# A change to a kernel

A Trainium2 kernel in Tile. Each change is traced through the code before it is run; then its result is given, and at the end why.

## The inputs

From the reference program:

~~~python
D_MODEL = 1024
BATCH = 1
SEQ = 512
DEPTH = 4
N_MIXERS = 3
D_FF = 4 * D_MODEL
Q_BLOCK = 128
ROPE_BASE = 10000.0
EPS = 1e-6
NEG_INF = -1e30
MLA_HEADS = 8
MLA_Q_RANK = 256
MLA_KV_RANK = 128
MLA_NOPE = 128
MLA_ROPE = 64
MLA_V = 128
SB_HEADS = 16
SB_HEAD_DIM = D_MODEL // SB_HEADS
RET_HEADS = 4
RET_KEY_DIM = D_MODEL // RET_HEADS
RET_VAL_DIM = 2 * D_MODEL // RET_HEADS
RET_CHUNK = 128
N_MLA_LAYERS = (DEPTH + 2) // 3
N_SB_LAYERS = (DEPTH + 1) // 3
N_RET_LAYERS = DEPTH // 3
DEPTH_2 = 1
HEAD_DIM = 64
ROPE_DIMS = HEAD_DIM // 4
ROPE_THETA = 500000.0
NORM_EPS = 1e-6
NEG_INF_2 = -1e30
NSA_HEADS = 8
NSA_KV_GROUPS = 2
NSA_Q_PER_KV = NSA_HEADS // NSA_KV_GROUPS
CMP_BLOCK = 32
CMP_STRIDE = 16
CMP_HIDDEN = 256
SLC_BLOCK = 64
SLC_TOPN = 16
FORCE_SCORE = 1e3
WIN = 512
NSA_QBLOCK = 64
DIL_PATTERNS = ((128, 1), (512, 4), (2048, 16))
DIL_GROUPS = len(DIL_PATTERNS)
DIL_HEADS_PER_GROUP = 4
DIL_WIDTH = DIL_HEADS_PER_GROUP * HEAD_DIM
DIL_BLOCK = 128
def setup_inputs(seed=0):
    out = dict(first_inputs(seed))
    for name, value in second_inputs(seed + 1).items():
        if name != "x":
            out[name + "_2"] = value
    return out
def setup_inputs(seed=0):
    import zlib
    import numpy as np
    out = dict(_drawn_inputs(seed))
    spreads = {}
    factors = {'mla_q_norm': 4.087,
     'ret_gn_g': 2.841,
     'norm1_g_2': 5.163,
     'nsa_q_norm_2': 8.0,
     'nsa_k_norm_2': 8.0,
     'cmp_pe_k_2': 8.0,
     'cmp_pe_v_2': 7.553,
     'dil_q_norm_2': 8.0,
     'dil_k_norm_2': 8.0,
     'norm2_g_2': 13.544}
    for name, (base, spread) in spreads.items():
        noise = np.random.default_rng([zlib.crc32(name.encode()), seed]).standard_normal(out[name].shape)
        drawn = base * np.exp(spread * noise) if base else spread * noise
        out[name] = __import__('jax').numpy.asarray(drawn.astype(out[name].dtype))
    for name, factor in factors.items():
        out[name] = (out[name] * factor).astype(out[name].dtype)
    return out
~~~

## The kernel

This version passes the check below. Parts that the changes do not touch are left out, as marked.

~~~python
import math
import numpy as np
import concourse.bass as bass
import concourse.tile as tile
from concourse import mybir
F32 = mybir.dt.float32
F32R = mybir.dt.float32r
BF = mybir.dt.bfloat16
I32 = mybir.dt.int32
U32 = mybir.dt.uint32
AF = mybir.ActivationFunctionType
OP = mybir.AluOpType
AX = mybir.AxisListType
PSUM = bass.MemoryType.PSUM
# ... lines 15 to 20 stand in the diff
TWO_PI_2 = float(np.frombuffer(np.uint32(np.float32(2 * math.pi - 6.28125).view(np.uint32) & 0xFFFFF000).tobytes(), np.float32)[0])
TWO_PI_3 = 2 * math.pi - TWO_PI_1 - TWO_PI_2
MAGIC = 12582912.0
def f32(t):
    return t.bitcast(F32)
def weave(*lists):
    items = []
    for li, l in enumerate(lists):
        for k, f in enumerate(l):
            items.append(((k + 0.5) / len(l), li, k, f))
    for it in sorted(items, key=lambda z: z[:3]):
        it[3]()
# ... lines 33 to 40 left out
class Net:
    def __init__(self, tc, a, out, upto=99):
# ... lines 43 to 45 left out
        self.sct = ["hnat"]
    def mm3(self, out, l, r, start, stop):
        mm = self.nc.tensor.matmul
# ... lines 49 to 54 stand in the diff
            nc.scalar.activation(hi, src, AF.Copy)
        else:
            nc.vector.tensor_copy(hi, src)
        if lo_eng == "dve":
            nc.vector.tensor_sub(lo, src, f32(hi))
        else:
            nc.gpsimd.tensor_sub(lo, src, f32(hi))
# ... lines 62 to 64 left out
            return self.g.tile([128, 1024], F32, tag="mod", bufs=4, name="ug")
        if self.wide and self.sn % 10 in (2, 5, 8):
            return self.g.tile([128, 1024], F32, tag="y", bufs=4, name="uy")
        return self.g.tile([128, 1024], F32, tag="wst", bufs=3, name="wst")
    def wload(self, src, k, n, lo_eng="pool", x=None):
        nc = self.nc
        st = self.stage()
        nc.sync.dma_start(st[:, : k * n], src)
        if x is None:
            self.wn += 1
            x = self.wn % (3 + self.wxn) >= 3
        pool, bufs = (self.wx, self.wxn) if x and self.wxn else (self.g, 3)
        th, tl = ("whi", "wlo") if pool is self.g or self.wtag is None else (self.wtag, self.wtag)
        hi = pool.tile([128, 1024], F32R, tag=th, bufs=bufs if th != tl else 3, name="whi")
        lo = pool.tile([128, 1024], F32R, tag=tl, bufs=bufs if th != tl else 3, name="wlo")
        self.split(hi[:, : k * n], lo[:, : k * n], st[:, : k * n], "act", lo_eng)
        v = lambda t: t[:, : k * n].rearrange("p (k n) -> p k n", k=k)
        return v(hi), v(lo)
    def rstd(self, parts, n, d):
        e = self.nc.vector
        sm = self.g.tile([128, 4, 8], F32, tag="rs", bufs=4, name="rs")
# ... lines 86 to 92 left out
        for _ in range(3):
# ... lines 94 to 100 left out
    def small(self, shape, tag, bufs=4, dt=F32):
        return self.g.tile(shape, dt, tag=tag, bufs=bufs, name=tag)
    def sumsq(self, src, acc, n=1024):
# ... lines 104 to 106 left out
        return self.pp.tile([128, 512], F32, tag="ps", bufs=2, name="ps")
    def tp(self):
        return self.pp.tile([128, 512], F32, tag="tp", bufs=2, name="tp")
    def row_bank(self):
        self.rn += 1
        return self.ps() if self.rn % 2 else self.tp()
    def acc(self):
        return self.pp.tile([128, 512], F32, tag="acc", bufs=4, name="acc")
    def transpose_into(self, src_blocks, hi, lo, bank=None):
        nc = self.nc
        p = self.acc() if bank is None else bank
        n = len(src_blocks)
        for j, s in enumerate(src_blocks):
            nc.tensor.transpose(p[:, j * 128 : (j + 1) * 128], s, self.ident)
        pv = p[:, : n * 128]
        if len(hi.shape) == 3:
            pv = pv.rearrange("p (n c) -> p n c", n=n)
        self.split(hi, lo, pv)
    def setup(self):
        nc, g, a = self.nc, self.g, self.a
        ident = g.tile([128, 128], F32, tag="ident", bufs=1, name="ident")
        nc.sync.dma_start(ident, a["ident"])
        self.ident = ident
        self.identb = g.tile([128, 128], BF, tag="identb", bufs=1, name="identb")
# ... lines 131 to 133 left out
        c = g.tile([128, 1024], F32, tag="hnat", bufs=2, name="c")[:, :8]
# ... lines 135 to 147 left out
        m = g.tile([128, 1024], F32, tag="hnat", bufs=2, name="mtmp")[:, :256].rearrange("p (m c) -> p m c", m=2)
# ... lines 149 to 153 left out
        cs = self.g.tile([128, 1024], F32, tag="mod", bufs=4, name="cs")
        cos, sin = cs[:, :512], cs[:, 512:]
        ia = self.g.tile([128, 1024], F32, tag="hnat", bufs=2, name="ia")
        kr = self.g.tile([128, 1024], F32, tag="hnat", bufs=2, name="kr")
# ... lines 158 to 162 left out
        for t, off, add in ((cos, 0.25, math.pi / 2), (sin, 0.0, 0.0)):
# ... lines 164 to 174 left out
    def ada(self, i, m, first=None):
# ... lines 176 to 179 left out
            row = pool.tile([1, 2, 1024], F32, tag="row", bufs=2, name="row")
# ... lines 181 to 191 left out
            out = g.tile([128, 1024], F32, tag="mod", bufs=4, name="mod")
# ... lines 193 to 201 left out
        acc = g.tile([128, 1024], F32, tag="adacc", bufs=1, name="adacc")
        for k in range(8):
            st = g.tile([128, 1024], F32, tag="wst", bufs=3, name="wst")
# ... lines 205 to 209 left out
        b = g.tile([128, 1024], F32, tag="hnat", bufs=2, name="adb")
        nc.sync.dma_start(b, a["ada_b"][i, m : m + 1, :].to_broadcast([128, 1024]))
        out = g.tile([128, 1024], F32, tag="mod", bufs=4, name="mod")
        gi = {1: 0, 2: 1, 4: 2, 5: 3}.get(m)
        if gi is not None:
            ng = g.tile([128, 1024], F32, tag="ng", bufs=1, name="ng")
# ... lines 216 to 222 left out
        elif m in (2, 5):
# ... lines 224 to 234 left out
            h = self.g.tile([128, 1024], F32, tag="hnat", bufs=2, name="hnat")
# ... lines 236 to 240 left out
        sl = slice(t * 128, t * 128 + 128)
# ... lines 242 to 255 left out
    def mm_nat(self, lhs, unit, nk, evac, tail=8, lo_eng="pool", unit_k=2):
# ... lines 257 to 287 left out
                gl = p.tile([128, 512], F32R, tag="gl", bufs=8, name="gl")
# ... lines 289 to 312 left out
            def mm2(c):
                def lhs(k, t):
                    gh, gl = gs[c * FT + k]
                    sl = slice(t * 128, t * 128 + 128)
                    return gh[:, sl], gl[:, sl]
                def unit(half, u):
                    return a["w2"][i, half, c * (FT // 2) + u]
                def evac(t, half, ps):
                    sl = slice(half * 512, half * 512 + 512)
                    if c == 0:
                        nc.scalar.activation(y[t][:, sl], ps, AF.Copy)
                    else:
                        nc.vector.tensor_add(y[t][:, sl], ps, y[t][:, sl])
                    if c == NCH - 1:
                        self.sumsq(y[t][:, sl], ss[t][:, half : half + 1], 512)
                        nc.gpsimd.tensor_mul(y[t][:, sl], y[t][:, sl], G[0][:, sl])
                        if half == 1:
                            self.post_norm(t, y[t], ss[t])
                            nxt(t)
                self.mm_nat(lhs, unit, FT, evac, tail=8 if c == NCH - 1 else 2)
# ... lines 333 to 341 left out
        uv = self.g.tile([128, 1024], F32, tag="hnat", bufs=2, name="uv")
# ... lines 343 to 347 left out
    def pair(self, pool, tag, bufs, shape=(128, 512)):
        return (pool.tile(list(shape), F32R, tag=tag + "h", bufs=bufs, name=tag + "h"),
                pool.tile(list(shape), F32R, tag=tag + "l", bufs=bufs, name=tag + "l"))
    def mla(self, j, hT, done, mid, cs, ws):
        nc, a, tc = self.nc, self.a, self.tc
        scale = 192.0 ** -0.5
        with tc.tile_pool(name="mla%d" % j, bufs=1) as p:
            self.wx, self.wxn = p, 2
            cos, sin = cs
            gn = self.g.tile([128, 1024], F32, tag="ng", bufs=1, name="gn")
# ... lines 358 to 372 left out
                ln = self.g.tile([128, 1024], F32, tag="hnat", bufs=2, name="ln")
# ... lines 374 to 408 left out
            W, Q, KK, PE_, PR, PS = {}, {}, {}, {}, {}, {}
            def load(hf):
                W[hf] = (self.wload(a["mla_qn"][j, hf], 2, 512), self.wload(a["mla_qp"][j, hf], 4, 256))
            def proj(h):
# ... lines 413 to 425 left out
                def pe_():
                    pq = []
                    w = W[h // 4][1]
                    for s in range(2):
                        ps = self.acc()
                        c0 = (h // 2 % 2) * 128
                        for k in range(2):
                            self.mm3(ps, (w[0][:, 2 * s + k, c0 : c0 + 128], w[1][:, 2 * s + k, c0 : c0 + 128]), (lat[0][:, k], lat[1][:, k]), k == 0, k == 1)
                        pq.append(ps)
                    PR[h // 2] = self.rope_pair(p, pq[0], pq[1], cos, sin)
# ... lines 436 to 453 stand in the diff
            def out(h):
                c0 = (h % 4) * 128
                v = V[h // 4]
                return self.attend(p, PS[h], lambda jj: (v[jj][:, 0, c0 : c0 + 128], v[jj][:, 1, c0 : c0 + 128]), oT[0][:, h], oT[1][:, h])
# ... lines 458 to 481 left out
    def sb(self, j, hT, done, mid):
        nc, a, tc, g = self.nc, self.a, self.tc, self.g
        scale = 64.0 ** -0.5
        with tc.tile_pool(name="sb", bufs=1) as po:
            oTf = po.tile([128, 8, 512], F32, tag="oTf", bufs=1, name="oTf")
            with tc.tile_pool(name="sbi", bufs=1) as p:
                self.wx, self.wxn = p, 1
                one = p.tile([128, 512], BF, tag="one", bufs=1, name="one")
# ... lines 490 to 496 stand in the diff
                        sl = slice(t * 128, t * 128 + 128)
# ... lines 498 to 504 stand in the diff
                    st = {}
                    def part(q):
# ... lines 507 to 514 left out
                def rows(h):
                    pr = h // 2
                    rs = slice(h % 2 * 64, h % 2 * 64 + 64)
# ... lines 518 to 528 stand in the diff
                        q = p.tile([128, 514], F32, tag="q", bufs=2, name="q")
                        nc.scalar.activation(f[:, :n], ps[:, :n], AF.Sigmoid, scale=-scale)
                        nc.scalar.activation(e, ps[:, :n], AF.Sigmoid, scale=scale)
                        nc.gpsimd.memset(q[:, n : n + 1], 1.0)
                        nc.vector.tensor_tensor_scan(q[:, 0:n][:, ::-1], f[:, :n][:, ::-1], one[:, :n], 1.0, op0=OP.mult, op1=OP.mult)
                        (nc.vector if t % 2 else nc.gpsimd).tensor_mul(e, e, q[:, 1 : n + 1])
# ... lines 535 to 545 stand in the diff
                    if s >= 3:
                        L.append(out(s - 3))
                    if 2 <= s <= 17:
                        L.append(rows(s - 2))
# ... lines 550 to 559 left out
        oT = [self.new_hT()]
# ... lines 561 to 570 left out
    def ret(self, j, hT, done, mid):
        nc, a, tc, g = self.nc, self.a, self.tc, self.g
        with tc.tile_pool(name="ret", bufs=1) as po:
            oTf = po.tile([128, 16, 512], F32, tag="oTf", bufs=1, name="oTf")
            cos, sin = self.rope_tables(1, False)
            with tc.tile_pool(name="reti", bufs=1) as p:
                GD, QK, V, SD, SG = {}, {}, {}, {}, {}
                def consts(h):
                    gd = g.tile([128, 1024], F32, tag="ng", bufs=1, name="gd")
# ... lines 580 to 591 left out
                        u = g.tile([128, 1024], F32, tag="hnat", bufs=2, name="u")
                        v = g.tile([128, 1024], F32, tag="hnat", bufs=2, name="v")
# ... lines 594 to 640 left out
                        sf = g.tile([128, 1024], F32, tag="hnat", bufs=2, name="sf")
# ... lines 642 to 674 left out
            with tc.tile_pool(name="reto", bufs=1) as p2:
                self.out_proj(oTf, 16, lambda half, u: a["ret_out"][j, half, u], done, p2)
    def softmax_row(self, p, ps, t, scale, gate=None):
        n = 128 * (t + 1)
        e = p.tile([128, n], F32, tag="P%d" % t, bufs=2, name="P")
        self.gated_row(e, ps[:, :n], scale, gate)
        return e
    def gated_row(self, e, ps, scale, gate):
        nc = self.nc
        sm = self.small([128, 4], "sm", 6)
        nc.vector.reduce_max(sm[:, 0:1], ps, axis=AX.X)
# ... lines 686 to 721 stand in the diff
    def bcast(self, src, n, tag="mod", bufs=4):
        t = self.g.tile([128, 1024], F32, tag=tag, bufs=bufs, name="bc")
        self.nc.sync.dma_start(t[:, :n], src.to_broadcast([128, n]))
        return t[:, :n]
    def scratch(self):
        self.nn += 1
        if self.nn % 2:
            tag = self.sct[self.nn // 2 % len(self.sct)]
            self.sc = self.g.tile([128, 2, 512], F32, tag=tag, bufs=2 if tag == "hnat" else 1, name="nr")
        return self.sc[:, 1 - self.nn % 2]
    def norm_rope(self, ps, n, gain, cs, np_=128):
# ... lines 733 to 736 left out
        sq, nat = w[:np_, 256 : 256 + n], w[:np_, :n]
# ... lines 738 to 748 left out
        bc = lambda s, d: s[:, None, :].to_broadcast([np_, nh, d])
# ... lines 750 to 755 left out
        steps, later, W = [], [], {}
# ... lines 757 to 772 left out
    def natural(self, lhs, units, ku, n, use):
        st = {}
        def unit(u):
            if u == 0:
                st["pv"] = [self.acc() for _ in range(4)]
            w = self.wload(units[u], ku, n)
            for kk in range(ku):
                k = u * ku + kk
                for t in range(4):
                    self.mm3(st["pv"][t][:, :n], lhs(k, t), (w[0][:, kk], w[1][:, kk]), k == 0, k == 7)
            if u == 8 // ku - 1:
                for t in range(4):
                    use(t, st["pv"][t][:, :n])
        return [lambda u=u: unit(u) for u in range(8 // ku)]
    def compress(self, pout, z, hT, cs, res):
# ... lines 788 to 810 stand in the diff
            Xs, ph = st["Xs"], st["ph"]
            w = self.wload(a["cmp_w1"][z, u], 4, 256)
            for kk in range(4):
                q = 4 * u + kk
                self.mm3(ph[:62, :256], (Xs[0][:, q], Xs[1][:, q]), (w[0][:, kk], w[1][:, kk]), q == 0, q == 15)
            if u == 3:
                st["hid"] = hid = st["c"][:62, 256:512]
                nc.scalar.activation(hid, ph[:62, :256], AF.Gelu_apprx_tanh)
# ... lines 819 to 824 left out
        def second():
            hs = st["hs"]
            w2 = self.wload(a["cmp_w2"][z], 2, 64)
            po = self.ps()
            for g_ in range(2):
# ... lines 830 to 843 stand in the diff
            for d in range(2):
                nc.vector.tensor_copy(dup[:31, :, d], nat.rearrange("p (g d) -> p g d", g=2))
            st["dup"] = dup
# ... lines 847 to 858 stand in the diff
        lhs = lambda k, t: (hT[0][:, k, t * 128 : t * 128 + 128], hT[1][:, k, t * 128 : t * 128 + 128])
        with tc.tile_pool(name="nsk", bufs=1) as pk:
# ... lines 861 to 870 stand in the diff
                gq, gk = gqk[:, :512], gqk[:, 512:]
                qT = self.pair(p, "qT", 1, (128, 4, 512))
                kT = self.pair(p, "kT", 1, (128, 4, 512))
                def use_q(pp):
                    def use(t, ps):
# ... lines 876 to 882 stand in the diff
                    dup = g.tile([128, 1024], F32, tag="mod", bufs=4, name="dup")
                    dv = dup[:, :512].rearrange("p (x d e) -> p x d e", x=4, d=2)
                    for d in range(2):
                        nc.scalar.activation(dv[:, :, d], nat.rearrange("p (x e) -> p x e", x=4), AF.Copy)
# ... lines 887 to 889 left out
                c0, c1 = (self.compress(pk, z, hT, rp[:31, 4], kv) for z in range(2))
                st = self.by_token(lhs, [(a["nsa_k"], use_k), (a["nsa_q"][0], use_q(0)), (a["nsa_q"][1], use_q(1))], 2)
                for f in st[:4]:
                    f()
# ... lines 894 to 905 stand in the diff
                gc = gates[:, 0].rearrange("p (h b) -> p h b", b=3)[:, :, 0]
                nc.vector.tensor_scalar(gc, gc, rm[:, 0:1], None, op0=OP.mult)
                PS, PO = {}, {}
# ... lines 909 to 949 stand in the diff
                    if s >= 1:
                        h, br = divmod(s - 1, 2)
                        if br == 0:
                            PO[h] = []
                            L.append([lambda: None, uses[h]])
                        L.append(out(h, br))
                    if s < 16:
                        h, br = divmod(s, 2)
# ... lines 958 to 964 left out
    def dil(self, hT, oT, fill):
        nc, a, tc, g = self.nc, self.a, self.tc, self.g
        scale = 0.125
        lhs = lambda k, b: (hT[0][:, k, b : 512 : 4], hT[1][:, k, b : 512 : 4])
        with tc.tile_pool(name="dil", bufs=1) as p:
# ... lines 970 to 972 left out
            m = self.g.tile([128, 1024], F32, tag="hnat", bufs=2, name="m")
# ... lines 974 to 980 left out
            for pr in range(2):
                T = self.pair(p, "t", 1, (128, 6, 512))
                qT, kT = [z[:, 0:3] for z in T], [z[:, 3:6] for z in T]
                def use_qk(x):
                    def use(b, ps):
                        nat = self.norm_rope(ps, 256, gn[:, x * 256 : x * 256 + 256], rp[:, b])
                        sl = slice(b * 128, b * 128 + 128)
                        bl = slice(2 * x, 2 * x + 2)
                        return lambda: self.transpose_into([nat[:, y * 128 : y * 128 + 128] for y in range(2)], T[0][:, bl, sl], T[1][:, bl, sl], self.tp())
                    return use
                steps = self.by_token(lhs, [(a["dil_qk"][pr, x], use_qk(x)) for x in range(3)], 3)
# ... lines 992 to 999 stand in the diff
                    PS[hh] = [None] * 4
                    def row(b):
                        sl = slice(b * 128, b * 128 + 128)
                        q = lambda x: (qT[0][rs, x, sl], qT[1][rs, x, sl])
# ... lines 1004 to 1012 left out
                        sm = p.tile([128, 8], F32, tag="smd", bufs=4, name="smd")
                        nc.vector.reduce_max(sm[:, 0:1], ps, axis=AX.X)
                        nc.vector.reduce_max(sm[:, 1:2], p2[:, :256], axis=AX.X)
                        nc.vector.tensor_scalar(sm[:, 3:4], sm[:, 0:1], sm[:, 1:2], -scale, op0=OP.max, op1=OP.mult)
                        e0 = p.tile([128, 512], F32, tag="P0", bufs=6, name="P0")
                        e1 = p.tile([128, 256], F32, tag="P1", bufs=6, name="P1")
                        nc.scalar.activation(e0, ps, AF.Exp, bias=sm[:, 3:4], scale=scale, accum_out=sm[:, 4:5])
# ... lines 1020 to 1031 stand in the diff
                            st["po"] = self.acc()
                        pt = self.pair(p, "pt", 2)
# ... lines 1034 to 1040 stand in the diff
                        st["pt", x + 3] = pt
                    def far2(x):
# ... lines 1043 to 1051 stand in the diff
                weave(out(0), rows(1))
                tail = [out(1)]
            weave(*tail, fill)
            self.sct = ["hnat"]
    def block2(self, hT):
        nc, a, tc, g = self.nc, self.a, self.tc, self.g
        lhs = lambda k, t: (hT[0][:, k, t * 128 : t * 128 + 128], hT[1][:, k, t * 128 : t * 128 + 128])
        with tc.tile_pool(name="b2", bufs=1) as pb, tc.tile_pool(name="b2d", bufs=1, space=bass.MemoryType.DRAM) as pd:
            Md = pd.tile([16, 128, 512], F32, tag="Md", bufs=1, name="Md")
# ... lines 1061 to 1067 stand in the diff
                nc.scalar.activation(s_, ps, AF.Copy)
                nc.sync.dma_start(Md[j], s_)
            fill = [lambda j=j: gate(j) for j in range(16)]
# ... lines 1071 to 1078 left out
            with tc.tile_pool(name="mg", bufs=1) as p:
# ... lines 1080 to 1112 left out
    def peer(self, hn, hT):
        nc, a, tc, g = self.nc, self.a, self.tc, self.g
        X, NT, N = 64, 128, 384
        self.wide = True
        with tc.tile_pool(name="peer", bufs=1) as p, tc.tile_pool(name="peerd", bufs=1, space=bass.MemoryType.DRAM) as pd:
# ... lines 1118 to 1131 left out
            Q = {}
# ... lines 1133 to 1137 left out
                q = g.tile([128, 2, 512], F32R, tag="hnat", bufs=2, name="q")
# ... lines 1139 to 1179 left out
                    eq = g.tile(B4, F32, tag="ng" if f else "adacc", bufs=1, name="eq")
# ... lines 1181 to 1208 left out
                oh = g.tile([128, 2, 4, 128], F32, tag="hnat", bufs=2, name="oh")
# ... lines 1210 to 1227 left out
            def hidden(i):
                for j in range(i, min(i + 3, NT)):
                    if j not in W:
                        W[j] = self.wload(a["peer_uT"][j], 8, 128)
                w = W[i]
                ps = self.tp()
                for k in range(8):
                    self.mm3(ps[:, :N], (w[0][:, k], w[1][:, k]), (hT[0][:, k, 128:], hT[1][:, k, 128:]), k == 0, k == 7)
                H = p.tile([128, N], F32, tag="H", bufs=4, name="H")
                nc.scalar.activation(H, ps[:, :N], AF.Gelu_apprx_tanh)
                if i < X:
                    nc.sync.dma_start(Hd[i], H)
                else:
                    HS[i] = H
# ... lines 1242 to 1339 left out
    def run(self):
        nc, tc, a = self.nc, self.tc, self.a
        with tc.tile_pool(name="g", bufs=1) as g, tc.tile_pool(name="pp", bufs=1, space=PSUM) as pp:
# ... lines 1343 to 1345 left out
            with tc.tile_pool(name="start", bufs=1) as p:
# ... lines 1347 to 1412 left out
def _units(w, ku, nb):
    K, N = w.shape
    return np.ascontiguousarray(
        w.reshape(K // (128 * ku), ku, 128, N // nb, nb).transpose(3, 0, 2, 1, 4)
    ).reshape(N // nb, K // (128 * ku), 128, ku * nb)
def _halves_swapped(w, d):
    K, N = w.shape
    return w.reshape(K, N // d, 2, d // 2)[:, :, ::-1].reshape(K, N)
def second_layout(n, o):
    w = n["w_in_2"]
    row = lambda v: np.ascontiguousarray(v).reshape(1, -1)
# ... lines 1424 to 1442 stand in the diff
    o["cmp_pe"], o["cmp_w1"], o["cmp_w2"] = np.stack(pe), np.stack(w1), np.stack(w2)
    d = dl.reshape(1024, 3, 3, 2, 128).transpose(3, 2, 0, 1, 4)
    d = d.reshape(2, 3, 1024, 384)
    o["dil_qk"] = np.stack([_units(np.concatenate([d[pr, 0], d[pr, 1]], axis=1), 4, 256) for pr in range(2)])
# ... lines 1447 to 1489 left out
        pe.append(np.stack([_units(np.concatenate([z, z], 1), 8, 128)[0, 0] for z in (kp, ks)]))
# ... lines 1491 to 1535 left out
~~~

## The check

Each version is built for the chip and then run in the instruction-level simulator with its race detector on. The run must end, and the outputs must be finite and agree with the reference within bounds. A version can fail by a data race, a semaphore race, a deadlock, NaN or inf, wrong values, a read of memory that it has not written, or a refusal by the build. The simulator fills memory that was never written with NaN and refuses most reads of bytes that still belong to an earlier tile. Tile gives a tile its slot at its first write; tiles of one tag take their slots in the order in which the code first writes them, while other ready work may be reordered; a deadlock over slots is found when the kernel is built.

## Change 1, to the kernel above

~~~diff
--- before.py
+++ after.py
@@ -15,6 +15,8 @@
 D = 1024
 S = 512
 EPS = 1e-6
+ACTN = 128
+ACTG = 384
 NEG = -1e30
 TWO_PI_1 = 6.28125
 TWO_PI_2 = float(np.float32(2 * math.pi - 6.28125))
@@ -49,6 +51,12 @@
         mm(out, l[0], r[0], start=start, stop=False)
         mm(out, l[0], r[1], start=False, stop=False)
         mm(out, l[1], r[0], start=False, stop=stop)
+    def mm2(self, out, l, r, start, stop):
+        self.nc.tensor.matmul(out, l, r[0], start=start, stop=False)
+        self.nc.tensor.matmul(out, l, r[1], start=False, stop=stop)
+    def join(self, dst, ps):
+        self.nc.scalar.activation(dst, ps[64:128], AF.Copy)
+        self.nc.vector.tensor_add(dst, ps[0:64], dst)
     def split(self, hi, lo, src, hi_eng="act", lo_eng="dve"):
         nc = self.nc
         if hi_eng == "act":
@@ -436,18 +444,20 @@
                 return [k_, q_] + ([pe_] if h % 2 == 0 else [])
             def pe_split(h):
                 PE_[h // 2] = self.pair(p, "qpe", 1)
-                self.split(PE_[h // 2][0], PE_[h // 2][1], PR[h // 2])
+                for e, d in enumerate(PE_[h // 2]):
+                    r, o = slice(e * 64, e * 64 + 64), slice(64 - e * 64, 128 - e * 64)
+                    self.split(d[r], d[o], PR[h // 2][r])
             def rows(h):
                 rs = slice(h % 2 * 64, h % 2 * 64 + 64)
                 PS[h] = [None] * 4
                 def row(t):
                     n = 128 * (t + 1)
-                    m = max(n, 256)
                     sl = slice(t * 128, n)
                     qq, kk, qpe = Q[h], KK[h], PE_[h // 2]
                     ps = self.row_bank()
-                    self.mm3(ps[:, :m], (qq[0][:, sl], qq[1][:, sl]), (kk[0][:, :m], kk[1][:, :m]), True, False)
-                    self.mm3(ps[:, :m], (qpe[0][rs, sl], qpe[1][rs, sl]), (kpe[0][rs, :m], kpe[1][rs, :m]), False, False)
+                    self.mm3(ps[:, :n], (qq[0][:, sl], qq[1][:, sl]), (kk[0][:, :n], kk[1][:, :n]), True, False)
+                    nc.tensor.matmul(ps[:, :n], qpe[h % 2][:, sl], kpe[0][:, :n], start=False, stop=False)
+                    nc.tensor.matmul(ps[:, :n], qpe[h % 2][rs, sl], kpe[1][rs, :n], start=False, stop=False)
                     nc.tensor.matmul(ps[:, sl], self.identb, self.masks[:, 0], start=False, stop=True)
                     PS[h][t] = self.softmax_row(p, ps, t, scale)
                 return [lambda t=t: row(t) for t in range(4)]
@@ -490,7 +500,7 @@
                 nc.vector.memset(one, 1.0)
                 V, QK, PS = {}, {}, {}
                 def make_v(gr):
-                    V[gr] = [g.tile([128, 2, 2, 256], F32R, tag="y", bufs=4, name="v") for _ in range(2)]
+                    V[gr] = [g.tile([128, 2, 4, 2, 64], F32R, tag="y", bufs=4, name="v") for _ in range(2)]
                     ws = [self.wload(a["sb_v"][j, gr, u], 4, 256) for u in range(2)]
                     def tok(t):
                         ps = self.acc()
@@ -498,7 +508,8 @@
                         for k in range(8):
                             w = ws[k // 4]
                             self.mm3(ps[:, :256], (hT[0][:, k, sl], hT[1][:, k, sl]), (w[0][:, k % 4], w[1][:, k % 4]), k == 0, k == 7)
-                        self.split(V[gr][t // 2][:, t % 2, 0], V[gr][t // 2][:, t % 2, 1], ps[:, :256])
+                        v = V[gr][t // 2][:, t % 2]
+                        self.split(v[:, :, 0], v[:, :, 1], ps[:, :256].rearrange("p (h d) -> p h d", d=64))
                     return [lambda t=t: tok(t) for t in range(4)]
                 def proj(pr, s):
                     w = self.wload(a["sb_qk"][j, s, pr], 8, 128)
@@ -518,11 +529,10 @@
                     PS[h] = [None] * 4
                     def row(t):
                         n = 128 * (t + 1)
-                        m = max(n, 256)
                         sl = slice(t * 128, n)
                         q, k = QK[pr, 0], QK[pr, 1]
                         ps = self.row_bank()
-                        self.mm3(ps[:, :m], (q[0][rs, sl], q[1][rs, sl]), (k[0][rs, :m], k[1][rs, :m]), True, False)
+                        self.mm3(ps[:, :n], (q[0][rs, sl], q[1][rs, sl]), (k[0][rs, :n], k[1][rs, :n]), True, False)
                         nc.tensor.matmul(ps[:, sl], self.identb, self.masks[:, 1], start=False, stop=True)
                         e = p.tile([128, n], F32, tag="P%d" % t, bufs=2, name="P")
                         f = p.tile([128, 512], F32, tag="f", bufs=2, name="f")
@@ -535,11 +545,9 @@
                         PS[h][t] = e
                     return [lambda t=t: row(t) for t in range(4)]
                 def out(h):
-                    c0 = (h // 2 % 2) * 128
                     rs = slice(h % 2 * 64, h % 2 * 64 + 64)
                     v = V[h // 4]
-                    return self.attend(p, PS[h], lambda jj: (v[jj // 2][:, jj % 2, 0, c0 : c0 + 128], v[jj // 2][:, jj % 2, 1, c0 : c0 + 128]),
-                                       oTf[rs, h // 2], None, rs)
+                    return self.attend(p, PS[h], lambda jj: v[jj // 2][:, jj % 2, h % 4].rearrange("p e d -> p (e d)"), oTf[rs, h // 2], None)
                 weave(make_v(0))
                 for s in range(19):
                     L = []
@@ -686,36 +694,38 @@
         nc.vector.tensor_scalar(sm[:, 1:2], sm[:, 0:1], -scale, None, op0=OP.mult)
         nc.scalar.activation(e, ps, AF.Exp, bias=sm[:, 1:2], scale=scale, accum_out=sm[:, 2:3])
         nc.vector.reciprocal(sm[:, 3:4], sm[:, 2:3])
+        act = e.shape[1] >= (ACTN if gate is None else ACTG)
         if gate is None:
-            nc.gpsimd.tensor_scalar(e, e, sm[:, 3:4], None, op0=OP.mult)
+            if act:
+                nc.scalar.activation(e, e, AF.Copy, scale=sm[:, 3:4])
+            else:
+                nc.gpsimd.tensor_scalar(e, e, sm[:, 3:4], None, op0=OP.mult)
+        elif act:
+            nc.vector.tensor_scalar(sm[:, 3:4], sm[:, 3:4], gate, None, op0=OP.mult)
+            nc.scalar.activation(e, e, AF.Copy, scale=sm[:, 3:4])
         else:
             nc.gpsimd.tensor_scalar(e, e, sm[:, 3:4], gate, op0=OP.mult, op1=OP.mult)
-    def attend(self, p, P, V, ohi, olo, rows=slice(0, 128), po=None, first=True, last=True):
+    def attend(self, p, P, V, ohi, olo, po=None, first=True, last=True):
         nc = self.nc
         st = {"po": [] if po is None else po}
         pts = [None] * 4
         def tr(jj):
             n = 512 - 128 * jj
-            if jj == 3:
-                pt = self.pair(p, "pz", 1, (128, 256))
-                for z in pt:
-                    nc.gpsimd.memset(f32(z[:, :128]), 0.0)
-                d = [z[:, 128:] for z in pt]
-            else:
-                pt = self.pair(p, "pt", 2)
-                pt = d = [z[:, :n] for z in pt]
-            self.transpose_into([P[t][:, jj * 128 : (jj + 1) * 128] for t in range(jj, 4)], d[0], d[1])
-            pts[jj] = pt
+            pts[jj] = [z[:, :n] for z in self.pair(p, "pt", 2)]
+            self.transpose_into([P[t][:, jj * 128 : (jj + 1) * 128] for t in range(jj, 4)], *pts[jj])
         def pv(jj):
             if not st["po"]:
                 st["po"].append(self.acc())
-            o = st["po"][0]
-            self.mm3(o[:, min(jj, 2) * 128 :], V(jj), pts[jj], first and jj == 0, last and jj == 3)
+            o = st["po"][0][:, jj * 128 :]
+            if olo is None:
+                self.mm2(o, V(jj), pts[jj], first and jj == 0, last and jj == 3)
+            else:
+                self.mm3(o, V(jj), pts[jj], first and jj == 0, last and jj == 3)
         def fin():
             if last:
-                o = st["po"][0][rows]
+                o = st["po"][0]
                 if olo is None:
-                    nc.scalar.activation(ohi, o, AF.Copy)
+                    self.join(ohi, o)
                 else:
                     self.split(ohi, olo, o)
         return [lambda: tr(0), lambda: tr(1), lambda: (pv(0), tr(2)), lambda: (pv(1), tr(3)), lambda: pv(2), lambda: (pv(3), fin())]
@@ -788,23 +798,23 @@
         nc, a, g = self.nc, self.a, self.g
         st = {}
         fl = lambda t: t.rearrange("p b n -> p (b n)")
-        def grouped(g_):
-            if g_ == 0:
-                st["c"] = c = g.tile([128, 1024], F32, tag=("adacc", "ng")[z], bufs=1, name="c")
-                nc.sync.dma_start(c[:, :16], a["cmp_pe"][z])
-                st["X"] = g.tile([128, 1024], F32, tag="mod", bufs=4, name="X")[:, :992].rearrange("p (q g n) -> p q g n", q=16, g=2)
-            w = self.wload(a["z_cmp"][z, g_], 8, 128)
+        def grouped():
+            st["c"] = c = g.tile([128, 1024], F32, tag=("adacc", "ng")[z], bufs=1, name="c")
+            nc.sync.dma_start(c[:, :32], a["cmp_pe"][z])
+            X = g.tile([128, 1024], F32, tag="mod", bufs=4, name="X")[:, :992].rearrange("p (q g n) -> p q g n", q=16, g=2)
+            w = self.wload(a["z_cmp"][z], 8, 128)
             ps = self.ps()
             for k in range(8):
                 self.mm3(ps, (w[0][:, k], w[1][:, k]), (hT[0][:, k], hT[1][:, k]), k == 0, k == 7)
             v = ps.rearrange("p (n q) -> p q n", q=16)
-            for hf in range(2):
-                r = slice(hf * 64, hf * 64 + 64)
-                nc.vector.tensor_tensor(st["X"][r, :, g_, :], v[r, :, hf : hf + 31], st["c"][r, :16, None].to_broadcast([64, 16, 31]), op=OP.add)
-            if g_ == 1:
-                Xs = [g.tile([128, 1024], F32R, tag="y", bufs=4, name="Xs")[:, :992] for _ in range(2)]
-                self.split(Xs[0], Xs[1], st["X"].rearrange("p q g n -> p (q g n)"))
-                st["Xs"] = [x.rearrange("p (q n) -> p q n", q=16) for x in Xs]
+            for g_ in range(2):
+                s = slice(g_ * 64, g_ * 64 + 64)
+                for hf in range(2):
+                    pe = c[s, hf * 16 : hf * 16 + 16, None].to_broadcast([64, 16, 31])
+                    nc.vector.tensor_tensor(X[hf * 64 : hf * 64 + 64, :, g_], v[s, :, hf : hf + 31], pe, op=OP.add)
+            Xs = [g.tile([128, 1024], F32R, tag="y", bufs=4, name="Xs")[:, :992] for _ in range(2)]
+            self.split(Xs[0], Xs[1], X.rearrange("p q g n -> p (q g n)"))
+            st["Xs"] = [x.rearrange("p (q n) -> p q n", q=16) for x in Xs]
         def hidden(u):
             if u == 0:
                 st["ph"] = self.ps()
@@ -830,14 +840,13 @@
                 for b in range(2):
                     s = slice(g_ * 31, g_ * 31 + 31)
                     self.mm3(po[:31, g_ * 64 : g_ * 64 + 64], (hs[0][:, b, s], hs[1][:, b, s]), (w2[0][:, b], w2[1][:, b]), b == 0, b == 1)
+            if z == 1:
+                res[1] = out = pout.tile([32, 2, 2, 64], F32R, tag="vc", bufs=1, name="vc")
+                nc.vector.memset(f32(out), 0.0)
+                self.split(out[:31, :, 0], out[:31, :, 1], po[:31, :128].rearrange("p (g d) -> p g d", g=2))
+                return
             dup = st["c"][:32, 512:768].rearrange("p (g d e) -> p g d e", g=2, d=2)
             nc.vector.memset(dup, 0.0)
-            if z == 1:
-                for d in range(2):
-                    nc.scalar.activation(dup[:31, :, d], po[:31, :128].rearrange("p (g d) -> p g d", g=2), AF.Copy)
-                res[1] = out = self.pair(pout, "vc", 1, (32, 2, 128))
-                self.split(out[0], out[1], dup.rearrange("p g d e -> p g (d e)"))
-                return
             gain = st["c"][:31, 768:896]
             nc.sync.dma_start(gain, a["kc_gain"].to_broadcast([31, 128]))
             nat = self.norm_rope(po[:31, :128], 128, gain, cs, 31)
@@ -847,12 +856,14 @@
         def last():
             if z == 1:
                 return
-            res[0] = out = self.pair(pout, "kc", 1, (128, 2, 32))
+            res[0] = out = self.pair(pout, "kc", 1, (128, 128))
+            for z_ in out:
+                nc.gpsimd.memset(f32(z_), 0.0)
             pt = self.ps()
             for g_ in range(2):
                 nc.tensor.transpose(pt[:, g_ * 32 : g_ * 32 + 32], st["dup"][:, g_].rearrange("p d e -> p (d e)"), self.ident[:32, :32])
-            self.split(fl(out[0]), fl(out[1]), pt[:, :64])
-        return [lambda: grouped(0), lambda: grouped(1)], [lambda u=u: hidden(u) for u in range(4)] + [turn, second, last]
+            self.split(out[0][:, :64], out[1][:, :64], pt[:, :64])
+        return [grouped], [lambda u=u: hidden(u) for u in range(4)] + [turn, second, last]
     def nsa(self, hT, oT, fill, pb):
         nc, a, tc, g = self.nc, self.a, self.tc, self.g
         scale = 0.125
@@ -861,10 +872,8 @@
             rp = pk.tile([128, 5, 32], F32, tag="rp", bufs=1, name="rp")
             nc.sync.dma_start(rp, a["rope2"][0:5].rearrange("t p c -> p t c"))
             with tc.tile_pool(name="nsa", bufs=1) as p:
-                cm = self.scratch()[:, :128].rearrange("p (t c) -> p t c", t=4)
+                cm = p.tile([128, 4, 32], F32, tag="cm", bufs=1, name="cm")
                 nc.sync.dma_start(cm, a["cmask"].rearrange("t p c -> p t c"))
-                cmb = p.tile([128, 4, 32], BF, tag="cmb", bufs=1, name="cmb")
-                nc.vector.tensor_copy(cmb, cm)
                 rm = p.tile([128, 1], F32, tag="rm", bufs=1, name="rm")
                 nc.sync.dma_start(rm, a["rowmask"])
                 gqk = self.bcast(a["qk_gain"], 768)
@@ -876,7 +885,15 @@
                         nat = self.norm_rope(ps, 256, gq[:, pp * 256 : pp * 256 + 256], rp[:, t])
                         sl = slice(t * 128, t * 128 + 128)
                         bl = slice(2 * pp, 2 * pp + 2)
-                        return lambda: self.transpose_into([nat[:, b * 128 : b * 128 + 128] for b in range(2)], qT[0][:, bl, sl], qT[1][:, bl, sl], self.tp())
+                        def later():
+                            pt = self.tp()
+                            for b in range(2):
+                                nc.tensor.transpose(pt[:, b * 128 : b * 128 + 128], nat[:, b * 128 : b * 128 + 128], self.ident)
+                            v = pt[:, :256].rearrange("p (b c) -> p b c", b=2)
+                            for e, d in enumerate(qT):
+                                r, o = slice(e * 64, e * 64 + 64), slice(64 - e * 64, 128 - e * 64)
+                                self.split(d[r, bl, sl], d[o, bl, sl], v[r])
+                        return later
                     return use
                 def use_k(t, ps):
                     nat = self.norm_rope(ps, 256, gk, rp[:, t])
@@ -894,12 +911,13 @@
                 weave(st[4:], c0[0] + c1[0], [fill.pop(0)])
                 V = [None] * 4
                 def use_v(t, ps):
-                    V[t] = vt = g.tile([128, 2, 512], F32R, tag="y", bufs=4, name="v")
-                    self.split(vt[:, 0], vt[:, 1], ps)
+                    if t % 2 == 0:
+                        V[t // 2] = g.tile([128, 2, 4, 2, 64], F32R, tag="y", bufs=4, name="v")
+                    v = V[t // 2][:, t % 2]
+                    self.split(v[:, :, 0], v[:, :, 1], ps[:, :256].rearrange("p (x d) -> p x d", d=64))
+                    nc.scalar.activation(gates[:, t], ps[:, 256:], AF.Sigmoid)
                 gates = p.tile([128, 4, 24], F32, tag="gates", bufs=1, name="gates")
-                gl = self.natural(lhs, a["nsa_g"], 8, 24, lambda t, ps: nc.scalar.activation(gates[:, t], ps, AF.Sigmoid))
-                weave(c0[1], c1[1], [fill.pop(0), fill.pop(0)] + gl)
-                weave(self.natural(lhs, a["nsa_v"], 2, 512, use_v), [fill.pop(0)])
+                weave(c0[1], c1[1], self.natural(lhs, a["nsa_v"], 2, 280, use_v), [fill.pop(0) for _ in range(3)])
                 kc, vc = kv[0], kv[1]
                 self.wx, self.wxn, self.wtag = None, 0, None
                 oT += [pb.tile([128, 2, 512], F32, tag="ob", bufs=3, name="oT") for _ in range(3)]
@@ -909,41 +927,55 @@
                 def small(h):
                     pr, g_ = h // 2, h // 4
                     rs = slice(h % 2 * 64, h % 2 * 64 + 64)
-                    Pc = []
+                    st = {}
+                    bc = lambda z: z[:, :, None].to_broadcast([128, 4, 32])
                     def row(t):
-                        ps = self.row_bank()
-                        sl = slice(t * 128, t * 128 + 128)
-                        self.mm3(ps[:, :32], (qT[0][rs, pr, sl], qT[1][rs, pr, sl]), (kc[0][rs, g_], kc[1][rs, g_]), True, False)
-                        nc.tensor.matmul(ps[:, :32], self.identb, cmb[:, t], start=False, stop=True)
-                        e = p.tile([128, 32], F32, tag="Pc", bufs=8, name="Pc")
-                        self.gated_row(e, ps[:, :32], scale, gates[:, t, 3 * h : 3 * h + 1])
-                        Pc.append(e)
+                        if t == 0:
+                            st["ps"] = self.row_bank()
+                        o = st["ps"][:, t * 128 : t * 128 + 128]
+                        q = qT[h % 2][:, pr, t * 128 : t * 128 + 128]
+                        nc.tensor.matmul(o, q, kc[0], start=True, stop=False)
+                        nc.tensor.matmul(o, q[rs], kc[1][rs], start=False, stop=True)
+                        if t == 3:
+                            v = st["ps"].rearrange("p (t x) -> p t x", t=4)[:, :, g_ * 32 : g_ * 32 + 32]
+                            st["e"] = e = p.tile([128, 4, 32], F32, tag="Pc", bufs=2, name="Pc")
+                            sm = self.small([128, 8], "sm", 6)
+                            m, r = sm[:, 0:4], sm[:, 4:8]
+                            nc.vector.tensor_tensor(e, v, cm, op=OP.add)
+                            nc.vector.reduce_max(m, e, axis=AX.X)
+                            nc.vector.tensor_tensor(e, e, bc(m), op=OP.subtract)
+                            nc.scalar.activation(e, e, AF.Exp, scale=scale)
+                            nc.vector.reduce_sum(r, e, axis=AX.X)
+                            nc.vector.reciprocal(r, r)
+                            nc.vector.tensor_tensor(r, r, gates[:, :, 3 * h], op=OP.mult)
+                            nc.vector.tensor_tensor(e, e, bc(r), op=OP.mult)
                     def use():
                         pt = self.acc()
                         for t in range(4):
-                            nc.tensor.transpose(pt[:32, t * 128 : t * 128 + 128], Pc[t], self.ident)
+                            nc.tensor.transpose(pt[:32, t * 128 : t * 128 + 128], st["e"][:, t], self.ident)
                         pct = tuple(z[:32] for z in self.pair(p, "pt", 2))
                         self.split(pct[0], pct[1], pt[:32])
-                        self.mm3(PO[h][0], (vc[0][:, g_], vc[1][:, g_]), pct, False, False)
-                    return [lambda t=t: row(t) for t in range(4)], use
+                        self.mm2(PO[h][0], vc[:, g_].rearrange("p e d -> p (e d)"), pct, False, False)
+                    return [lambda: [row(t) for t in range(4)]], use
                 def rows(h, br):
                     pr, kx = h // 2, 2 * br + h // 4
                     rs = slice(h % 2 * 64, h % 2 * 64 + 64)
                     PS[h, br] = [None] * 4
                     def row(t):
                         n = 128 * (t + 1)
-                        m = max(n, 256)
                         sl = slice(t * 128, n)
                         ps = self.row_bank()
-                        self.mm3(ps[:, :m], (qT[0][rs, pr, sl], qT[1][rs, pr, sl]), (kT[0][rs, kx, :m], kT[1][rs, kx, :m]), True, False)
+                        q = qT[h % 2][:, pr, sl]
+                        nc.tensor.matmul(ps[:, :n], q, kT[0][:, kx, :n], start=True, stop=False)
+                        nc.tensor.matmul(ps[:, :n], q[rs], kT[1][rs, kx, :n], start=False, stop=False)
                         nc.tensor.matmul(ps[:, sl], self.identb, self.masks[:, 0], start=False, stop=True)
                         PS[h, br][t] = self.softmax_row(p, ps, t, scale, gates[:, t, 3 * h + 1 + br : 3 * h + 2 + br])
                     return [lambda t=t: row(t) for t in range(4)]
                 def out(h, br):
-                    c0 = (2 * br + h // 4) * 128
+                    x = 2 * br + h // 4
                     rs = slice(h % 2 * 64, h % 2 * 64 + 64)
-                    return self.attend(p, PS[h, br], lambda jj: (V[jj][:, 0, c0 : c0 + 128], V[jj][:, 1, c0 : c0 + 128]),
-                                       oT[h // 4][rs, h // 2 % 2], None, rs, PO[h], br == 0, br == 1)
+                    return self.attend(p, PS[h, br], lambda jj: V[jj // 2][:, jj % 2, x].rearrange("p e d -> p (e d)"),
+                                       oT[h // 4][rs, h // 2 % 2], None, PO[h], br == 0, br == 1)
                 uses = {}
                 for s in range(17):
                     L = []
@@ -992,8 +1024,8 @@
                 weave(steps, *tail, take(1))
                 V = [None] * 4
                 def use_v(b, ps):
-                    V[b] = vt = g.tile([128, 2, 512], F32R, tag="y", bufs=4, name="v")
-                    self.split(vt[:, 0, :384], vt[:, 1, :384], ps)
+                    V[b] = vt = g.tile([128, 8, 2, 64], F32R, tag="y", bufs=4, name="v")
+                    self.split(vt[:, :6, 0], vt[:, :6, 1], ps.rearrange("p (x d) -> p x d", d=64))
                 PS = {}
                 def rows(hh):
                     rs = slice(hh * 64, hh * 64 + 64)
@@ -1020,12 +1052,13 @@
                         nc.scalar.activation(e1, p2[:, :256], AF.Exp, bias=sm[:, 3:4], scale=scale, accum_out=sm[:, 5:6])
                         nc.vector.tensor_add(sm[:, 6:7], sm[:, 4:5], sm[:, 5:6])
                         nc.vector.reciprocal(sm[:, 7:8], sm[:, 6:7])
-                        nc.gpsimd.tensor_scalar(e0, e0, sm[:, 7:8], None, op0=OP.mult)
+                        nc.scalar.activation(e0, e0, AF.Copy, scale=sm[:, 7:8])
                         nc.gpsimd.tensor_scalar(e1, e1, sm[:, 7:8], None, op0=OP.mult)
                         PS[hh][b] = (e0, e1)
                     return [lambda b=b: row(b) for b in range(4)]
                 def out(hh, pr=pr, V=V, PS=PS):
                     rs = slice(hh * 64, hh * 64 + 64)
+                    v = lambda b, x: V[b][:, 2 * x + hh].rearrange("p e d -> p (e d)")
                     st = {}
                     def near(c):
                         if c == 0:
@@ -1034,7 +1067,7 @@
                         self.transpose_into([PS[hh][b][0][:, c * 128 : c * 128 + 128] for b in range(4)], pt[0], pt[1])
                         st["pt", c] = pt
                     def near2(c):
-                        self.mm3(st["po"], (V[c][:, 0, 0:128], V[c][:, 1, 0:128]), st["pt", c], c == 0, False)
+                        self.mm2(st["po"], v(c, 0), st["pt", c], c == 0, False)
                     def far(x):
                         pt = self.pair(p, "pt", 2)
                         self.transpose_into([PS[hh][b][1][:, x * 128 - 128 : x * 128] for b in range(4)], pt[0], pt[1])
@@ -1043,9 +1076,9 @@
                         pt = st["pt", x + 3]
                         for b in range(4):
                             sl = slice(b * 128, b * 128 + 128)
-                            self.mm3(st["po"][:, sl], (V[b][:, 0, x * 128 : x * 128 + 128], V[b][:, 1, x * 128 : x * 128 + 128]), (pt[0][:, sl], pt[1][:, sl]), False, x == 2 and b == 3)
+                            self.mm2(st["po"][:, sl], v(b, x), (pt[0][:, sl], pt[1][:, sl]), False, x == 2 and b == 3)
                         if x == 2:
-                            nc.scalar.activation(oT[2][rs, pr].rearrange("p (i b) -> p b i", b=4), st["po"][rs].rearrange("p (b i) -> p b i", b=4), AF.Copy)
+                            self.join(oT[2][rs, pr].rearrange("p (i b) -> p b i", b=4), st["po"].rearrange("p (b i) -> p b i", b=4))
                     return [lambda: near(0), lambda: near(1), lambda: (near2(0), near(2)), lambda: (near2(1), near(3)), lambda: (near2(2), far(1)),
                             lambda: (near2(3), far(2)), lambda: far2(1), lambda: far2(2)]
                 weave(rows(0), self.natural(lhs, a["dil_v"][pr], 2, 384, use_v), take(1))
@@ -1061,7 +1094,7 @@
             oTf = []
             def gate(j):
                 w = self.wload(a["merge_g"][j], 8, 128)
-                ps = self.row_bank()
+                ps = self.row_bank() if j > 3 else self.tp()
                 for k in range(8):
                     self.mm3(ps, (w[0][:, k], w[1][:, k]), (hT[0][:, k], hT[1][:, k]), k == 0, k == 7)
                 s_ = pb.tile([128, 512], F32, tag="mgs", bufs=1, name="mgs")
@@ -1424,19 +1457,17 @@
     o["norm1_g"], o["norm2_g"] = row(n["norm1_g_2"]), row(n["norm2_g_2"])
     cuts = np.cumsum([0, 512] + [128] * 6 + [24, 2304, 2048])
     q, kc, vc, ks, vs, kw, vw, gt, dl, mg = (w[:, cuts[i] : cuts[i + 1]] for i in range(10))
-    dup = lambda z: np.concatenate([z, z], axis=1)
-    o["z_cmp"] = np.stack([np.stack([_units(dup(z[:, g * 64 : g * 64 + 64]), 8, 128)[0, 0] for g in range(2)]) for z in (kc, vc)])
+    o["z_cmp"] = np.stack([_units(z, 8, 128)[0, 0] for z in (kc, vc)])
     o["nsa_q"] = _units(q, 4, 256)
     o["nsa_k"] = _units(np.concatenate([ks, kw], 1), 4, 256)[0]
-    o["nsa_v"] = _units(np.concatenate([dup(z[:, g * 64 : g * 64 + 64]) for z in (vs, vw) for g in range(2)], 1), 2, 512)[0]
-    o["nsa_g"] = _units(gt, 8, 24)[0]
+    o["nsa_v"] = _units(np.concatenate([vs, vw, gt], 1), 2, 280)[0]
     kn = n["nsa_k_norm_2"]
     o["qk_gain"] = row(np.concatenate([np.tile(n["nsa_q_norm_2"], 8), kn[1], kn[1], kn[2], kn[2]]))
     o["kc_gain"] = row(np.tile(kn[0], 2))
     pe, w1, w2 = [], [], []
     for z in "kv":
         e = n["cmp_pe_%s_2" % z]
-        pe.append(np.concatenate([e[:16].T, e[16:].T], axis=0))
+        pe.append(np.tile(np.concatenate([e[:16].T, e[16:].T], axis=1), (2, 1)))
         v = n["cmp_w1_%s_2" % z].reshape(2, 4, 4, 64, 256)
         w1.append(v.transpose(1, 0, 3, 2, 4).reshape(4, 128, 1024))
         w2.append(_units(n["cmp_w2_%s_2" % z], 2, 64)[0, 0])
~~~

### Trace

1. Hunks in order.
- `ACTN`, `ACTG`: row widths from which the softmax rescale moves to ScalarE.
- `mm2`: two matmuls with one stationary `l` holding [hi|lo] columns. `join`: adds PSUM partitions 0:64 and 64:128.
- mla `pe_split`/`rows`: the `qpe` pair is packed hi/lo across partition halves; width `n` replaces `m`.
- sb: `V` becomes [128,2,4,2,64] (tag "y"), width `n`, `out` uses mm2/join.
- `gated_row`: Copy with a pointer scale, in place.
- `attend`: "pz" and its memsets go; the output is `po[:, jj*128:]`.
- `compress`: one `grouped`, `c[:, :32]`, `vc` [32,2,2,64], `kc` widened to (128,128).
- nsa: `cm` in fp32, packed `qT`, `use_v` 280 wide with gates, new weave, batched `small`, two-matmul `rows`.
- dil: `V` [128,8,2,64], mm2, join into a strided view.
- `gate`: `tp` for j ≤ 3.
- Host layouts: `z_cmp`, `nsa_v`, `pe`.

2. Packed q. For e=0, r=0:64 and o=64:128: tile 0 gets hi of the even head on 0:64 and its lo on 64:128. For e=1, tile 1 gets hi of the odd head on 64:128 and lo on 0:64. In `split`, `tensor_sub(lo, src, f32(hi))` has `src` and `hi` both on r, so the two inputs start together and only the output moves by 64. In mla `src` is `PR` (from the left-out `rope_pair`), on the same r as `hi`. `qpe[h%2][:, sl]` against `kpe[0]` over 128 rows gives hi·khi + lo·khi provided k is duplicated on both halves. The host line `np.concatenate([z, z], 1)` for `(kp, ks)` and the nsa loop `for d in range(2)` into `dv[:, :, d]` supply that. The second matmul `q[rs]` × `k[1][rs]` is hi·klo, since hi sits on rs. All three terms are present.

3. mm2 and join. The stationary operand is [128 keys, (e d)] = 128 columns. Output partitions 0:64 hold Vhi·(Phi+Plo), and 64:128 hold Vlo·(Phi+Plo). In `join`, `activation(dst, ps[64:128])` is followed by `tensor_add(dst, ps[0:64], dst)`. That is one PSUM input and one SBUF input, so the rule of at most one PSUM input holds. For odd h, `dst` starts at 64 and `ps` at 0. The Trainium skill ("VectorE: DVE Perf Modes") states the start-partition refusal for SBUF inputs, and only one input here is in SBUF. Tile orders the ScalarE read and the VectorE read of the bank.

4. `attend` without "pz". jj=0 writes columns 0:512 with start, jj=1 128:512, jj=2 256:512, jj=3 384:512; widths 512, 384, 256, 128 equal those of `pts[jj]`. Tag "pt" has bufs 2 and now four users: `tr(2)` follows `pv(0)` and `tr(3)` follows `pv(1)`, so each slot's reader is traced before the next write. In nsa, `use` takes a "pt" pair as the second of two items, at weave position 0.75. The attend items sit at 0.083, 0.25, 0.417, 0.583, 0.75 and 0.917, and the list with `use` has the lower index, so `use` runs after `tr(3)` and before `pv(2)`. Live then are pt2 and pt3, both slots, and `pct` is a third. Does that lock? `pct`'s split waits for pt2's release, which needs `pv(2)`. `pv(2)` is traced after `use`'s mm2, and both accumulate into `PO[h][0]`: mm2 writes columns 0:512, `pv(2)` writes 256:512 of the same tile.

5. Following step 4. The dependency pass records a write-after-write edge per tile access history, so `pv(2)` depends on the mm2 of `use`. That mm2 reads `pct`. `pct`'s first write needs a free slot of "pth". The slots for head 0, br 0:
- `tr(0)`: slot A. `tr(1)`: slot B.
- `pv(0)` frees A, and `tr(2)` takes A.
- `pv(1)` frees B, and `tr(3)` takes B.
- `use` asks for a slot: A is freed by `pv(2)`, B by `pv(3)`.

Tiles of one tag are first written in code order, so `pct` cannot slip in ahead of pt3. `pv(3)` writes 384:512 of the same tile and also follows `use`'s mm2. The cycle is: `pct` write → release of pt2 or pt3 → `pv(2)`/`pv(3)` → mm2 of `use` → `pct`.

6. Why did the old code with the same order survive? There `tr(3)` took `self.pair(p, "pz", 1, ...)`, so only pt2 held a "pt" slot at 0.75 and B was free for `pct`. Removing "pz" removes that spare. Is the order certain? The printed lines `L.append([lambda: None, uses[h]])` and then `L.append(out(h, br))` are unchanged. The key (1+0.5)/2 = 0.75 ties with (4+0.5)/6 = 0.75, both exact in floating point, and `li` breaks the tie for `use`. The `weave` call itself is left out; were the order reversed, `pv(2)` would run first and free A. The printed `L` order does not show that.

7. `small`. Four start/stop groups run in one bank on disjoint columns t*128, each finished before the next start. A later start clears bits, not data, so `v` reads correct values. `kc` columns 64:128 are memset zeros, and g_*32 selects columns 0:32 or 32:64. The mask is added before the max, as before. `gates[:, :, 3*h]` is [128,4] and matches `r`. The `sm` tile here is [128,8], and its tag is sized to the maximum.

8. `grouped`. `v[s, :, hf:hf+31]` has n up to 31 of 32. `pe` is the SBUF input, on s; `v` is in PSUM. The host `pe` is [64,32] tiled to [128,32], so `c[s, hf*16+q]` = e[16hf+q, d], which matches position 16(n+hf)+q. `vc` row 31 stays zero from the memset.

9. New weave. `natural` holds all four "acc" tiles from unit 0 (0.125) to unit 3 (0.875). The printed compress steps use `ps`; `turn` is left out. Fills j=1..3 use `tp`, which keeps them off the two `ph` tiles in "ps". Tag "y" (bufs 4): four `Xs` are released after `hidden(3)` at 0.5, before `V` is written at 0.875. `gates` is bound before `use_v` runs, and `ps[:, 256:]` is 24 wide.

10. dil. `vt[:, :6]` takes 384 = 6×64 columns, and index 2x+hh is at most 5. `join` views are [64,4,128] on both sides. The fp32r matmuls of width 128 and 280 are new; the Trainium skill does not say they are refused.

11. Weighing. The values and operands traced are consistent. The slot cycle of steps 4 to 6 arises at s=1 of nsa on every schedule: three live "pt" pairs against bufs 2, with the releasing matmuls ordered behind the waiting one. A slot deadlock is found at build time, before any simulation. The forecast is a deadlock.

Verdict before the run: it deadlocks (chance of passing: 10 in 100).

### Result

The version deadlocked.

~~~text
DeadlockException: Deadlock detected!
Tile ug_28982 (needed by I-28983, InstDMACopy from kernel.py::80) is waiting for a slot of tag 'mod' of pool 'g' (bufs=4); all of that tag's slots are held by bc_25662, bc_28478, ug_28890, ug_28936.
Tile pth_23922 (needed by I-23924, InstActivation from kernel.py::63) is waiting for a slot of tag 'pth' (without tag= or offset=, a tile's tag is its name) of pool 'nsa' (bufs=2); all of that tag's slots are held by pth_23891, pth_23911.
Tile acc_23988 (needed by I-23989, InstMatmult from kernel.py::128) is waiting for a slot of tag 'acc' (without tag= or offset=, a tile's tag is its name) of pool 'pp' (bufs=4); all of that tag's slots are held by acc_23888, acc_23917, acc_23946, acc_23967.
Tile whi_24965 (needed by I-24967, InstActivation from kernel.py::63) is waiting for a slot of tag 'whi' (without tag= or offset=, a tile's tag is its name) of pool 'g' (bufs=3); all of that tag's slots are held by whi_24260, whi_24495, whi_24730.
Tile P_24075 (needed by I-24079, InstActivation from kernel.py::695) is waiting for a slot of tag 'P3' of pool 'nsa' (bufs=2); all of that tag's slots are held by P_23840, P_23936.
Tile P_24096 (needed by I-24100, InstActivation from kernel.py::695) is waiting for a slot of tag 'P2' of pool 'nsa' (bufs=2); all of that tag's slots are held by P_23861, P_23957.
Tile wst_25603 (needed by I-25604, InstDMACopy from kernel.py::80) is waiting for a slot of tag 'wst' (without tag= or offset=, a tile's tag is its name) of pool 'g' (bufs=3); all of that tag's slots are held by wst_24963, wst_25198, wst_25433.
Tile ps_24208 (needed by I-24209, InstMatmult from kernel.py::969) is waiting for a slot of tag 'ps' (without tag= or offset=, a tile's tag is its name) of pool 'pp' (bufs=2); all of that tag's slots are held by ps_24071, ps_24167.
[cut]
~~~

## Trying a fix

Steps 4 to 6 found it. The message matches: `pth_23922` is `pct`, and `pth_23891` and `pth_23911` are the `tr(2)` and `tr(3)` pairs holding both slots. The list is cut. Giving only `tr(3)` its own 128-column pair restores the spare without the zero padding.

~~~diff
--- before.py
+++ after.py
@@ -712,5 +712,6 @@
         def tr(jj):
             n = 512 - 128 * jj
-            pts[jj] = [z[:, :n] for z in self.pair(p, "pt", 2)]
+            pair = self.pair(p, "pz", 1, (128, 128)) if jj == 3 else self.pair(p, "pt", 2)
+            pts[jj] = [z[:, :n] for z in pair]
             self.transpose_into([P[t][:, jj * 128 : (jj + 1) * 128] for t in range(jj, 4)], *pts[jj])
         def pv(jj):
~~~

At `use`, `pv(1)` has freed one "pt" slot, so `pct` can be written before `pv(2)`. The new pair costs 1 KiB per partition where the old "pz" cost 2 KiB, and each `tr(3)` follows the previous head's `pv(3)`. The other waits, 'mod' among them, look like followers of the blocked matmuls. A second lock in dil or later, or a wrong value that the deadlock hid, remains the risk. Chance of passing: 86 in 100.

The patched version passed the check.

The run confirms that the slot cycle is gone and that no second fault remains for the check; the patched version was not run on a chip. The patch cures the fault. It gives up only `tr(3)`'s share of tag "pt", for 1 KiB per partition in each pool that calls `attend`. Taking `pct` off tag "pt" would be another place to mend.

## Why change 1 failed

The rule comes from the code and the message: a slot is freed only after its tile's last reader, here `pv(2)` or `pv(3)`, and both write `PO[h][0]` after the `mm2` in `use`, which reads the waiting tile. In the earlier kernel `tr(3)` used "pz", so `use` found a free "pt" slot.

On a chip. The build stops while the instructions are being ordered, so no program exists and nothing reaches a chip.

The trace in hindsight. Steps 4 to 6 decided it: the tie at 0.75, the slot count and the lost "pz" spare all recount correctly, and the patched version passed once that spare was restored.

Step 10 is false in "matmuls of width 128 and 280 are new". The old `far2` already ran `mm3` into 128-column slices of `st["po"]`, so of the two at most 280 is new.

Step 6 rested on the left-out `weave` call, and the message bears out the order it assumed. Step 9 rested on the left-out `turn` and on no unprinted `fill.pop`; step 2 rested on the left-out `rope_pair`. The message does not name step 11's "s=1", which remains likely.

The trace named no second fault, and the run shows none. The patched version keeps the widths, `join` and packed q, so they build and match in the simulator.

To carry over. When a change puts a further tile on a shared tag, as when one leaves a tag of its own, count that tag's live tiles at each point of the woven order, ties included. If the count exceeds `bufs`, check whether the readers that would free a slot are ordered, by any dependency, behind work that needs the waiting tile. Here the order came from writes to the same accumulator.
